# A change to a kernel

A Trainium2 kernel in raw Bass. Each change is traced through the code before it is run; then its result is given, and at the end why.

## The inputs

From the reference program:

~~~python
D_MODEL = 1024
BATCH = 1
SEQ = 512
DEPTH = 1
CHUNK = 64
Q_BLOCK = 128
HEAD_DIM = 64
N_DIFF_HEADS = 4
N_SB_HEADS = 8
DIFF_WIDTH = N_DIFF_HEADS * 2 * HEAD_DIM
SB_WIDTH = N_SB_HEADS * HEAD_DIM
MIX_WIDTH = DIFF_WIDTH + SB_WIDTH
IN_WIDTH = 3 * MIX_WIDTH
D_FF = 4 * D_MODEL
ROPE_THETA = 10000.0
NORM_EPS = 1e-6
N_MOD = 6
DEPTH_2 = 2
N_MIXERS = 2
EXPAND = 2
D_INNER = EXPAND * D_MODEL
CONV_WIDTH = 31
CONV_IN_PROJ = 3 * D_INNER
RET_HEADS = 4
RET_QK_DIM = D_MODEL // RET_HEADS
RET_V_DIM = D_INNER // RET_HEADS
RET_IN_PROJ = 2 * RET_HEADS * RET_QK_DIM + 2 * D_INNER
CHUNK_2 = 128
ROPE_BASE = 10000.0
EPS = 1e-6
N_CONV_LAYERS = (DEPTH_2 + 1) // 2
N_RET_LAYERS = DEPTH_2 // 2
_first_inputs = second_inputs
_narrow_inputs = second_inputs
M_HEADS = 8
M_DQK = 64
M_DV = 128
M_QK = M_HEADS * M_DQK
M_V = M_HEADS * M_DV
M_CONV = 4
S_HEADDIM = 64
S_INNER = D_MODEL
S_HEADS = S_INNER // S_HEADDIM
S_GROUPS = 4
S_STATE = 128
S_CONV = 4
D_FF_3 = 2752
FFN_CONV = 3
def setup_inputs(seed=0):
    out = dict(first_inputs(seed))
    for name, value in second_inputs(seed + 1).items():
        if name != "x":
            out[name + "_2"] = value
    for name, value in third_inputs(seed + 2).items():
        if name != "x":
            out[name + "_3"] = value
    return out
def setup_inputs(seed=0):
    import zlib
    import numpy as np
    out = dict(_drawn_inputs(seed))
    spreads = {}
    factors = {'mix_norm_g': 3.235, 'lambda_q1': 5.858, 'lambda_k2': 8.0, 'diff_subln_g': 4.43}
    for name, (base, spread) in spreads.items():
        noise = np.random.default_rng([zlib.crc32(name.encode()), seed]).standard_normal(out[name].shape)
        drawn = base * np.exp(spread * noise) if base else spread * noise
        out[name] = __import__('jax').numpy.asarray(drawn.astype(out[name].dtype))
    for name, factor in factors.items():
        out[name] = (out[name] * factor).astype(out[name].dtype)
    return out
~~~

## The kernel

This version passes the check below. Parts that the changes do not touch are left out, as marked.

~~~python
import math
from contextlib import ExitStack, contextmanager
import concourse.bass as bass
import numpy as np
from concourse import mybir
F32 = mybir.dt.float32
F32R = mybir.dt.float32r
I32 = mybir.dt.int32
ALU = mybir.AluOpType
ACT = mybir.ActivationFunctionType
AX_X = mybir.AxisListType.X
ds = bass.ds
P = 128
S = 512
NB = S // P
D = 1024
# ... lines 17 to 25 left out
M_HEADS, M_CONV = 8, 4
# ... lines 27 to 32 left out
EXP_AND_LOG = "natural_log_exp_and_others"
# ... lines 34 to 70 left out
def _two_pi_parts():
    rest, parts = 2.0 * math.pi, []
# ... lines 73 to 82 left out
def col(st, name, c, rows=P):
# ... lines 84 to 86 left out
def sems(nc, ctx, prefix, names):
    taken = {s.num for s in FINISHED}
    made = []
    for n in names.split():
        s = ctx.enter_context(nc.semaphore(f"{prefix}_{n}"))
        while s.num in taken:
            s = ctx.enter_context(nc.semaphore(f"{prefix}_{n}_instead_of_{s.num}"))
        made.append(s)
    CURRENT.extend(made)
    SEMS_OF.setdefault(id(ctx), []).extend(made)
    return made
# ... lines 98 to 110 left out
def meeting(nc, name):
    ctx = ExitStack()
    met, = sems(nc, ctx, name, "met")
# ... lines 114 to 142 left out
        before = meeting(nc, f"{name}{n}")
        for engine in ("sync", "gpsimd"):
# ... lines 145 to 165 left out
def load_parts(nc, st, t):
    ctx = ExitStack()
    (cleared, lam_in, heads_in, rows_in, x_in, turned, params_out, xt_turned, x_out,
     lam_done, c_in, c_act, squares_in, first_rows_in, others_in) = sems(
# ... lines 170 to 174 left out
    moves, r, st.col0 = [], 0, {}
    def place(name, vec):
        nonlocal r
        n = vec.shape[0]
        st.col0[name] = r
        full = n // P
        at = 0
        while at < full:
# ... lines 183 to 185 left out
            r, at = r + k, at + k
# ... lines 187 to 221 left out
    def _(act):
# ... lines 223 to 230 left out
        for c in range(KC):
            act.wait_ge(xt_turned, c + 1)
            act.activation(st.X[:, c, :], st.PS[:, c % 4, :], ACT.Copy).then_inc(x_out, 1)
# ... lines 234 to 278 left out
    def _(act):
        act.wait_ge(turned, 2)
        act.activation(st.params[:, P:5 * P], st.PS[:, 4, :], ACT.Copy)
        act.activation(st.params[:, 5 * P:n_rows], st.PS[:, 5, 0:tail_rows], ACT.Copy).then_inc(params_out, 1)
# ... lines 283 to 307 left out
def modulation_parts(nc, st, t, c_act, first_turned, norm_sum):
# ... lines 309 to 312 left out
    landed = sems(nc, ctx, "ada", " ".join(f"landed{s}" for s in range(N)))
    free = sems(nc, ctx, "ada", " ".join(f"free{s}" for s in range(N)))
    asked, added, by_pe, later_added, later_summed = sems(
# ... lines 316 to 324 left out
    part, credits, rest, later_v = (Part(c) for c in (ctx, *(ExitStack() for _ in range(3))))
# ... lines 326 to 437 left out
def norm_part(nc, st, name, src, width, eps, gain, shift=None, out=None, split=None, centre=False,
# ... lines 439 to 441 left out
    squared, added, rstd_in, scaled = sems(nc, ctx, name, "squared added rstd scaled")
    total, centred = sems(nc, ctx, name, "total centred") if centre else [None, None]
    silued, timed = sems(nc, ctx, name, "silued timed") if silu else [None] * 2
    hi_in, lo_in = sems(nc, ctx, name, "hi lo") if split else [None, None]
# ... lines 446 to 448 left out
    TOTAL, SUMSQ = (st.PS[:, k, :] for k in banks)
# ... lines 450 to 468 left out
    def _(act):
        act.drain()
        for c in range(n):
# ... lines 472 to 477 left out
            act.activation(sq[:, c % NSQ, :], src[c], ACT.Square).then_inc(squared, 1)
# ... lines 479 to 481 left out
        act.activation(rstd, sq[:, 0, :], ACT.Exp, scale=-0.5).then_inc(rstd_in, 1)
        def hi(c):
            if times:
                act.wait_ge(timed, c + 1)
            if shift and not silu and not out:
                act.activation(split[0][c], y[c], ACT.Identity, bias=shift[c]).then_inc(hi_in, 1)
            else:
                act.activation(split[0][c], y[c], ACT.Copy).then_inc(hi_in, 1)
        LAG = 3 if silu else 0
        for c in range(n + LAG):
            if c < n and (silu or split or shift_after):
                act.wait_ge(scaled, c + 1)
# ... lines 494 to 501 left out
    def _(dve):
# ... lines 503 to 509 left out
        dve.wait_ge(rstd_in, 1)
        b_folded = shift and not silu and not out
        def lo(c):
            dve.wait_ge(hi_in, c + 1)
            dve.scalar_tensor_tensor(split[1][c], y[c], shift[c] if b_folded else 0.0,
                                     split[0][c].bitcast(F32), ALU.add, ALU.subtract).then_inc(lo_in, 1)
        MULT, LO = 2, (5 if times else 3)
        dve.drain()
        for c in range(n + LO):
            if c < n:
                dve.scalar_tensor_tensor(y[c], src[c], gain[c], rstd, ALU.mult, ALU.mult).then_inc(scaled, 1)
# ... lines 521 to 526 left out
def first_norm_parts(nc, st, src, eps, gain, shift, hi, lo, scratch, eps_in):
    ctx = ExitStack()
    squared, added, rstd_in, scaled, hi_in, lo_in = sems(nc, ctx, "n1", "squared added rstd scaled hi lo")
# ... lines 530 to 536 left out
    def _(act):
        act.drain()
        for c in range(KC):
            if c >= 4:
                act.wait_ge(added, c - 3)
            act.activation(scratch[:, c % 4, :], src[c], ACT.Square).then_inc(squared, 1)
# ... lines 543 to 546 left out
        act.activation(rstd, scratch[:, 0, :], ACT.Exp, scale=-0.5).then_inc(rstd_in, 1)
    @apply.scalar
    def _(act):
        for c in range(KC):
            act.wait_ge(scaled, c + 1)
            act.activation(hi[c], y[c % 2], ACT.Identity, bias=shift[c]).then_inc(hi_in, 1)
    @apply.vector
    def _(dve):
        def low(c):
            dve.wait_ge(hi_in, c + 1)
            dve.scalar_tensor_tensor(lo[c], y[c % 2], shift[c], hi[c].bitcast(F32),
                                     ALU.add, ALU.subtract).then_inc(lo_in, 1)
        dve.wait_ge(rstd_in, 1)
        dve.drain()
        for c in range(KC + 2):
# ... lines 562 to 564 left out
            if c < KC:
                dve.scalar_tensor_tensor(y[c % 2], src[c], gain[c], rstd, ALU.mult, ALU.mult).then_inc(scaled, 1)
    return sums, apply, norm_sum, lambda k: (lo_in, k + 1)
class EarlyNorm:
    def __init__(self, nc, st, name, src_seg, eps, gain, split, shift=None, inner=None, scratch=19):
        self.nc, self.st, self.src, self.eps, self.gain, self.split = nc, st, src_seg, eps, gain, split
        self.shift, self.inner = shift, inner
        self.ctx = ExitStack()
        (self.raw_hi, self.raw_lo, self.squared, self.added, self.total, self.rstd_in, self.made, self.hi_in,
         self.lo_in) = sems(
# ... lines 575 to 577 left out
        if inner:
            self.mixed, self.gained, self.rescaled = sems(nc, self.ctx, name, "mixed gained rescaled")
# ... lines 580 to 590 left out
        src_seg.after = self.after_tile
# ... lines 592 to 602 left out
    def scalar(self, act):
        st, X = self.st, self.st.X
        def squares(c):
# ... lines 606 to 610 left out
            for k, out in enumerate(self.halves_of_squares(c)):
                ins = act.activation(out, X[:, c, :], ACT.Square,
                                     scale=self.inner[0][c] if self.inner and k == 0 else D ** -0.5)
            ins.then_inc(self.squared, 1)
        def raw(c):
            act.activation(self.RH[c], X[:, c, :], ACT.Copy, scale=self.gain[c]).then_inc(self.raw_hi, 1)
        act.preload_act_table_set(EXP_AND_LOG)
# ... lines 618 to 632 left out
        act.activation(self.rstd, self.acc[0], ACT.Exp, scale=-0.5).then_inc(self.rstd_in, 1)
        act.activation(self.wide, self.acc[0], ACT.Exp, scale=-0.5).then_inc(self.rstd_in, 1)
        if self.inner:
            act.activation(self.inner[2], self.acc[1], ACT.Exp, scale=-0.5).then_inc(self.rstd_in, 1)
        for c in range(8):
            act.wait_ge(self.made, c + 1)
            y = st.PS[:, 4 + c % 2, :]
            if self.shift:
                act.activation(self.split[0][c], y, ACT.Identity, bias=self.shift[c]).then_inc(self.hi_in, 1)
            else:
                act.activation(self.split[0][c], y, ACT.Copy).then_inc(self.hi_in, 1)
        for c in range(8 * bool(self.inner)):
            act.activation(X[:, c, :], X[:, c, :], ACT.Copy, scale=self.inner[3][c]).then_inc(self.gained, 1)
# ... lines 646 to 660 left out
    def vector(self, dve):
        st, X = self.st, self.st.X
# ... lines 663 to 673 left out
        dve.wait_ge(self.rstd_in, 1)
        def low(c):
            dve.wait_ge(self.hi_in, c + 1)
            dve.scalar_tensor_tensor(self.split[1][c], st.PS[:, 4 + c % 2, :], self.shift[c] if self.shift else 0.0,
                                     self.split[0][c].bitcast(F32), ALU.add, ALU.subtract).then_inc(self.lo_in, 1)
# ... lines 679 to 703 left out
    def take(self, dve, acc, freed):
        st = self.st
        dve.wait_ge(self.rstd_in, 2)
        wide = self.wide.rearrange("p (o n) -> p o n", o=1).to_broadcast([P, 2, S])
        dve.tensor_tensor(self.first, acc, wide, ALU.mult)
        dve.drain().then_inc(freed, 1)
        if self.shift:
            dve.wait_ge(self.total, self.shift_total)
            v = st.vec_sum
            dve.tensor_copy(v[:, 0:4], st.PS[:, 7, 0:4])
            dve.drain()
            parts = v[:, 0:4].rearrange("p (b n) -> p b n", n=2)
            dve.tensor_tensor(v[:, 4:6], parts[:, :, 0], parts[:, :, 1], ALU.add)
            dve.drain()
            for b in range(2):
                dve.tensor_scalar(self.first[:, b, :], self.first[:, b, :], v[:, 4 + b:5 + b], None, ALU.add)
# ... lines 720 to 734 stand in the diff
        scratch = st.spare if scratch is None else scratch
        spare = lambda k: scratch[:, k, :]
        bank = lambda k: st.PS[:, k, :]
        self.acc, self.rest, self.rest_sq = spare(0), spare(1), spare(2)
        self.sq = [spare(k) for k in ((3, 4, 5, 6, 12, 13, 14, 15) if pre else range(3, 11))]
        self.own = [spare(7), spare(9), spare(8), spare(9), spare(8), spare(9), spare(10), spare(11)]
        self.TOTAL, self.SUMSQ, self.REST = bank(4), bank(5), bank(7)
        self.pivot = self.offset = bank(6)
        self.square_mean = bank(4)
        self.rstd = bank(7) if split else spare(11)
# ... lines 745 to 756 stand in the diff
        return self.lo_in, k + 1
    def after_tile(self, dve, i, p):
        X = self.st.X
        for c in (4 * i + 2 * p, 4 * i + 2 * p + 1):
            if not 1 <= c < self.EARLY:
                continue
            dve.drain()
            if self.pre:
                dve.wait_ge(self.gained, c + 1)
                dve.tensor_tensor(self.own[0], self.own[0], self.own[c], ALU.add)
            dve.tensor_tensor(self.acc, X[:, 0, :] if c == 1 else self.acc, X[:, c, :],
                              ALU.add).then_inc(self.added, 1)
        if (i, p) == (1, 0):
            dve.wait_ge(self.pivot_in, 1)
            for c in range(self.EARLY):
                dve.tensor_tensor(X[:, c, :], X[:, c, :], self.pivot, ALU.subtract).then_inc(self.centred, 1)
    def within_tile(self, pe, i, p, k):
        if (i, p) != (1, 1):
            return
        if k == self.sums_at:
            pe.wait_ge(self.added, self.EARLY - 1)
            pe.matmul(self.TOTAL, self.st.ones, self.acc, start=True, stop=True).then_inc(self.total, 1)
        if k == self.squares_at:
            for c in range(self.squares_within):
                self.square(pe, c)
    def square(self, pe, c):
        pe.wait_ge(self.squared, c + 1)
        pe.matmul(self.SUMSQ, self.st.ones, self.sq[c], start=(c == 0 and not self.pre),
                  stop=(c == KC - 1)).then_inc(self.summed, 1)
    def tensor(self, pe):
        X, ones = self.st.X, self.st.ones
# ... lines 788 to 799 stand in the diff
        for c in (6, 7):
            self.square(pe, c)
    def scalar(self, act):
        st, X = self.st, self.st.X
        act.drain()
        if not self.pre:
            act.preload_act_table_set(EXP_AND_LOG)
        def own(c):
            act.wait_ge(*self.src.result_ready(c))
            if 3 <= c < 6:
                act.wait_ge(self.added, c - 2)
            act.activation(self.own[c], X[:, c, :], ACT.Square, scale=self.weight)
            act.drain()
            act.activation(X[:, c, :], X[:, c, :], ACT.Copy, scale=self.pre[0][c]).then_inc(self.gained, 1)
        def square(c):
            act.wait_ge(self.centred, c + 1)
            act.activation(self.sq[c], X[:, c, :], ACT.Square).then_inc(self.squared, 1)
        for c in range(self.EARLY if self.pre else 0):
            own(c)
        act.wait_ge(self.total, 1)
        act.activation(self.pivot, self.TOTAL, ACT.Copy, scale=1.0 / (self.EARLY * P)).then_inc(self.pivot_in, 1)
        for c in range(self.EARLY):
            square(c)
        for c in (6, 7) if self.pre else ():
# ... lines 824 to 829 stand in the diff
        act.activation(self.rstd, self.sq[0], ACT.Exp, scale=-0.5).then_inc(self.rstd_in, 1)
        if not self.split:
            for c in range(KC):
                act.wait_ge(self.scaled, c + 1)
                act.activation(X[:, c, :], X[:, c, :], ACT.Identity, bias=self.bias[c]).then_inc(self.hi_in, 1)
            return
        for c in range(KC):
            act.wait_ge(self.scaled, c + 1)
            act.activation(self.split[0][c], X[:, c, :], ACT.Identity, bias=self.bias[c]).then_inc(self.hi_in, 1)
        for c in range(KC):
            act.wait_ge(self.lo_in, c + 1)
            act.activation(X[:, c, :], X[:, c, :], ACT.Identity, bias=self.bias[c])
    def second_half(self, pool):
        X = self.st.X
        pool.wait_ge(self.offset_in, 1)
        pool.wait_ge(self.squared, KC)
        for c in range(self.HALF, KC):
            pool.tensor_tensor(X[:, c, :], X[:, c, :], self.rest, ALU.subtract).then_inc(self.taken_off, 1)
    def vector(self, dve):
        X = self.st.X
        dve.drain()
        for c in (6, 7):
            if self.pre:
# ... lines 853 to 867 stand in the diff
        dve.drain()
        def low(c):
            dve.wait_ge(self.hi_in, c + 1)
            dve.scalar_tensor_tensor(self.split[1][c], X[:, c, :], self.bias[c], self.split[0][c].bitcast(F32),
                                     ALU.add, ALU.subtract).then_inc(self.lo_in, 1)
        LAG = 1
        for c in range(KC + LAG):
            if c < KC:
                if c >= self.HALF:
                    dve.wait_ge(self.taken_off, c - self.HALF + 1)
                dve.scalar_tensor_tensor(X[:, c, :], X[:, c, :], self.gain[c], self.rstd,
                                         ALU.mult, ALU.mult).then_inc(self.scaled, 1)
            if c >= LAG and self.split:
# ... lines 881 to 885 left out
def split_part(nc, st, name, src, hi, lo):
    ctx = ExitStack()
    made, hi_in, lo_in = sems(nc, ctx, name, "made hi lo")
    part = Part(ctx)
    part.ready = lambda k: (lo_in, k + 1)
    @part.scalar
    def _(act):
        act.wait_ge(made, 1)
        for c in range(len(src)):
            act.activation(hi[c], src[c], ACT.Copy).then_inc(hi_in, 1)
    @part.vector
    def _(dve):
        dve.drain().then_inc(made, 1)
        for c in range(len(src)):
            dve.wait_ge(hi_in, c + 1)
            dve.tensor_tensor(lo[c], src[c], hi[c].bitcast(F32), ALU.subtract).then_inc(lo_in, 1)
# ... lines 902 to 909 left out
class Seg:
    def __init__(self, w, rhs, rounds, phases, stride=2 * TW, mode="features", row0=0, rows=D, width=TW, ready=None, pieces=None):
# ... lines 912 to 915 left out
        self.made_by = self.beside = self.beside_load = self.after = self.early = self.within = None
# ... lines 917 to 925 left out
    def posted_at(self, i, p):
        at = [q for q, ph in enumerate(self.phases) if ph.dve]
        return i * len(at) + (self.post0 + at.index(p) + 1)
    def staged_at(self, i, p):
        at = [q for q, ph in enumerate(self.phases) if ph.stages]
        return i * len(at) + (self.stage0 + at.index(p) + 1)
    def made_at(self, i, p):
        at = [q for q, ph in enumerate(self.phases) if ph.halves]
        return i * len(at) + (self.made0 + at.index(p) + 1)
# ... lines 935 to 969 left out
def weights_sems(nc, name):
    ctx = ExitStack()
    return ctx, sems(nc, ctx, name, "landed0 landed1 acc_free0 acc_free1 split_done multiplied staged posted "
                                    "taken asked made rounded pair_split")
def weights_part(st, ctx, weight_sems, steps):
# ... lines 975 to 978 left out
    for g in steps:
        if isinstance(g, Part):
# ... lines 981 to 997 left out
        before = sum((g.base + q) % 2 == slot for q in range(p))
# ... lines 999 to 1009 left out
    def among_products(pe, g, j, ks):
# ... lines 1011 to 1017 left out
        hi, lo = g.rhs
# ... lines 1019 to 1043 left out
    def _(sp):
        def seg(g):
            full, rem = divmod(g.rows, P)
            body = g.w[g.row0:g.row0 + full * P, :].rearrange("(k p) n -> p k n", p=P)
            for t, turn, slot, i, p in seg_tiles(sp, g):
# ... lines 1049 to 1052 left out
                if g.pieces:
                    for at, c0, n in g.pieces:
                        sp.dma_start(dst[:, 0:full, at:at + n], body[:, :, ds(c0, n)]).then_inc(landed[slot], 16)
# ... lines 1056 to 1064 left out
    def _(dve):
        def seg(g):
# ... lines 1067 to 1071 left out
            for t, turn, slot, i, p in seg_tiles(dve, g):
# ... lines 1073 to 1084 left out
                if ph.halves:
                    ins.then_inc(made, 1)
                    hi, lo = (h[:, ds(i * 4 + (2 * p + g.chunk0), 2), :] for h in ph.halves)
# ... lines 1088 to 1127 left out
    def _(pe):
        def seg(g):
            parts = kparts(g)
            for t, turn, slot, i, p in seg_tiles(pe, g):
# ... lines 1132 to 1136 left out
                hi, lo = g.rhs
# ... lines 1138 to 1171 left out
    def _(act):
        for s in range(SLOTS):
            act.nop().then_inc(freed[s], 1)
        def round_stage(g, ph, i, p):
            act.wait_ge(made, g.made_at(i, p))
            act.activation(ph.halves[0][:, ds(i * 4 + (2 * p + g.chunk0), 2), :], st.stage[:, g.stage_of(p), :, :],
                           ACT.Copy).then_inc(rounded, 1)
# ... lines 1179 to 1211 left out
def to_chunks(st, c0, func=ACT.Copy, scale=1.0, step=4):
# ... lines 1213 to 1228 left out
def add_to_x(st, gate=None, x_scale=1.0):
# ... lines 1230 to 1241 left out
def rope_parts(nc, st, t, tables_free, groups=((0, 4, 1), (5, 2, 6), (3, 7))):
    ctx = ExitStack()
    tables_in, rotated, by_sin, done = sems(nc, ctx, "rope", "tables_in rotated by_sin done")
# ... lines 1245 to 1276 left out
def attention_part(nc, st, rope_done, hi, lo):
    ctx = ExitStack()
    (scored, maxed, exped, weighted, turned, wt_copied, summed, squared, ss_in, rstd_in, head_out) = sems(
        nc, ctx, "diff", "scored maxed exped weighted turned wt_copied summed squared ss rstd head_out")
    z_in, logged, sp_in, joined, suffixed, a_in, pv_done, pair_out, opened, hi_in, lo_in = sems(
        nc, ctx, "stick", "z logged softplus joined suffixed a pv pair_out opened hi lo")
    later_of, first_of = (lambda h: 2 * h + 1), (lambda h: 2 * h + 2)
    DH, SH, scale = DIFF_W // P, 8, 64 ** -0.5
# ... lines 1285 to 1307 left out
    def _(pe):
# ... lines 1309 to 1318 left out
        def turn(n):
# ... lines 1320 to 1323 left out
            if qb == 1 and h:
                pe.wait_ge(rstd_in, h)
# ... lines 1326 to 1328 left out
        def weigh(n):
# ... lines 1330 to 1336 left out
            if qb == NB - 1:
                mm.then_inc(summed, 1)
# ... lines 1339 to 1415 left out
    def _(act):
# ... lines 1417 to 1442 left out
        def copy_pair(c):
            act.wait_ge(pv_done, 2 * c + 2)
            act.activation(st.A[:, 12 + c, :], S_OUT, ACT.Copy).then_inc(pair_out, 1)
# ... lines 1446 to 1454 left out
        def copy_wt(n):
            act.wait_ge(turned, n + 1)
            w = (n % NB + 1) * P
            act.activation(WT(n)[:, 0:w], TURNED[:, 0:w], ACT.Copy).then_inc(wt_copied, 1)
        def head_square(h):
            act.wait_ge(summed, h + 1)
# ... lines 1461 to 1463 left out
        def head_rstd(h):
# ... lines 1465 to 1469 left out
            act.activation(RSTD, LN, ACT.Exp, scale=-0.5).then_inc(rstd_in, 1)
        def high(c):
            if c < DH:
                act.wait_ge(head_out, c + 1)
            act.activation(hi[c], RESULT[c], ACT.Copy).then_inc(hi_in, 1)
# ... lines 1475 to 1503 left out
    def _(dve):
# ... lines 1505 to 1543 left out
        def head_norm(h):
            dve.wait_ge(rstd_in, h + 1)
            dve.scalar_tensor_tensor(st.A[:, h, :], st.A[:, h, :], st.subln, RSTD,
                                     ALU.mult, ALU.mult).then_inc(head_out, 1)
        def low(c):
            dve.wait_ge(hi_in, SPLIT.index(c) + 1)
            dve.tensor_tensor(lo[c], RESULT[c], hi[c].bitcast(F32), ALU.subtract).then_inc(lo_in, 1)
# ... lines 1551 to 1579 left out
def rotary_parts(nc, st, t, memory_free, chunk_ready):
    ctx = ExitStack()
    pos_in, angled, sine = sems(nc, ctx, "rotary", "pos angled sine")
# ... lines 1583 to 1594 left out
        act.activation(half_sin, ang, ACT.Sin, scale=0.5).then_inc(sine, 1)
# ... lines 1596 to 1629 left out
def retention_part(nc, st, t):
    ctx = ExitStack()
    decay_in, scored, decayed, pv_done, copied, squared, added, ss_in, rstd_in, normed = sems(
# ... lines 1633 to 1643 left out
    def _(pe):
# ... lines 1645 to 1660 left out
        def square_sum(h):
            pe.wait_ge(added, 3 * (h + 1))
            if h:
                pe.wait_ge(rstd_in, h)
# ... lines 1665 to 1741 left out
def gates_parts(nc, st, rows_ready):
# ... lines 1743 to 1746 left out
    part, rest = Part(ctx), Part(ExitStack())
# ... lines 1748 to 1783 left out
        act.activation(t1, t1, ACT.Exp, scale=-1.0)
# ... lines 1785 to 1787 left out
        act.activation(floor, t2, ACT.Exp, scale=-1.0).then_inc(floor_in, 1)
    @rest.tensor
    def _(pe):
        pe.wait_ge(scanned, 1)
        pe.wait_ge(floor_in, 1)
        for n, rows in enumerate((g_i, floor)):
            for b in range(NB):
                at = (n * NB + b) * M_HEADS
# ... lines 1796 to 1798 left out
def mlstm_part(nc, st, beside, rows_beside, next_beside):
    ctx = ExitStack()
    (scored, spread, exped, weighted, pv_done, kept, squared, measured, rstd_in, scaled, turned, head_out) = sems(
        nc, ctx, "ml", "scored spread exped weighted pv kept squared measured rstd scaled turned head_out")
# ... lines 1803 to 1809 left out
    at = lambda b: slice(b * P, S)
# ... lines 1811 to 1976 left out
def steps_parts(nc, st, rows_ready):
    ctx = ExitStack()
    biased, logged, rate_in, dt_in, summed, ended, decayed, turned, free, cols_in = sems(
# ... lines 1980 to 1983 left out
    part, rest = Part(ctx), Part(ExitStack())
    rest.cols_in = cols_in
# ... lines 1986 to 2026 left out
        act.activation(t1, t1, ACT.Exp, scale=-1.0)
# ... lines 2028 to 2045 left out
def mamba_inputs_part(nc, st, name, first, x_ready, banks_free):
    ctx = ExitStack()
    turned, scaled = sems(nc, ctx, name, "turned scaled")
# ... lines 2049 to 2061 left out
    def _(dve):
        for c in range(first, first + 4):
            dve.wait_ge(turned, c - first + 1)
            dve.tensor_tensor(XT[:, :, c * P:(c + 1) * P].rearrange("p b (r n) -> p b r n", r=2),
                              st.PS[:, 4 + c % 4, :].rearrange("p (b r n) -> p b r n", b=NB, r=2),
                              dt[:, :, 2 * c:2 * c + 2].unsqueeze(3).to_broadcast([P, NB, 2, 64]),
                              ALU.mult).then_inc(scaled, 1)
    return part
def mamba_parts(nc, st, b_ready, c_ready, x_done, beside):
    ctx = ExitStack()
    (bt_in, bt_kept, end_in, dec_in, cb_in, kept, late_kept, xd_in, s_in, state_in, spread, exped, weighted, pv_done,
     crossed, joined, turned, out_in, taken) = sems(
# ... lines 2074 to 2122 left out
    def _(act):
        for b in range(NC):
            act.wait_ge(bt_in, b + 1)
            act.activation(BT[b], st.PS[:, 4 + b, :], ACT.Copy).then_inc(bt_kept, 1)
        act.wait_ge(end_in, 1)
        act.activation(st.spare[:, 9, 192:256], st.PS[:, 7, 0:64], ACT.Copy).then_inc(dec_in, 1)
# ... lines 2129 to 2141 left out
    def _(act):
        act.wait_ge(s_in, 1)
        act.activation(STATE[0], S_NEW, ACT.Copy).then_inc(state_in, 1)
        for g in range(2):
            act.wait_ge(cb_in, g + 1)
            act.activation(st.A[:, 24 + g, :], scores(g), ACT.Copy).then_inc(kept, 1)
# ... lines 2148 to 2289 left out
def group_norm_parts(nc, st, src, gain, hi, lo, src_ready):
    ctx = ExitStack()
    squared, ss_in, rstd_in, scaled, hi_in, done = sems(nc, ctx, "gn", "squared ss rstd scaled hi done")
# ... lines 2293 to 2296 left out
    def _(act):
        for c in range(8):
            act.wait_ge(*src_ready(c))
            act.activation(SQ(c), src[c], ACT.Square).then_inc(squared, 1)
# ... lines 2301 to 2307 left out
    def _(act):
        act.preload_act_table_set(EXP_AND_LOG)
        for g in range(S_GROUPS):
# ... lines 2311 to 2313 left out
            act.activation(SQ(2 * g), SQ(2 * g), ACT.Exp, scale=-0.5).then_inc(rstd_in, 1)
        for c in range(8):
            act.wait_ge(scaled, c + 1)
            act.activation(hi[c], src[c], ACT.Copy).then_inc(hi_in, 1)
    @part.vector
    def _(dve):
        dve.drain()
        for c in range(8 + 3):
            if c < 8:
                dve.wait_ge(rstd_in, c // 2 + 1)
                dve.scalar_tensor_tensor(src[c], src[c], gain[c], SQ(c // 2 * 2),
                                         ALU.mult, ALU.mult).then_inc(scaled, 1)
            if c >= 3:
                dve.wait_ge(hi_in, min(c - 1, 8))
                dve.tensor_tensor(lo[c - 3], src[c - 3], hi[c - 3].bitcast(F32), ALU.subtract).then_inc(done, 1)
    return squares, part
def store_part(nc, st, out, chunk_done):
    ctx = ExitStack()
    turned, half_copied, vector_copied, scalar_copied, stored = sems(
# ... lines 2333 to 2353 left out
    def _(act):
        act.wait_ge(turned, 8)
        for b in range(2):
            act.activation(Y[:, b, half(1)], st.PS[:, 2 * b + 1, :], ACT.Copy).then_inc(scalar_copied, 1)
# ... lines 2358 to 2380 left out
def param(st, name, c, m=P):
    return st.params[0:m, ds(c + st.col0[name], 1)]
def conv_tiles(st, w, rhs, n, col0, dst, name, bias, taps, first=0):
    def dve(e, acc, i, p):
        return short_conv(st, e, st.A[:, ds(i * 4 + (dst + 2 * p), 2), :], acc, taps,
                          lambda k, b, m: param(st, f"{name}{k}", i * 4 + (2 * p + b + first)), (P, P))
    def act(e, acc, i, p):
        for b in range(2):
            x = st.A[:, ds(i * 4 + (dst + 2 * p + b), 1), :]
            ins = e.activation(x, x, ACT.Silu, bias=param(st, bias, i * 4 + (2 * p + b + first)))
        return ins
    return tiles(w, rhs, n, col0, act=act, dve=dve, order="dve+act")
def conv_module_steps(nc, st, w, rhs, rescale):
    ctx = ExitStack()
    products, half_in, begun, gate_free, pool_done, going, summed = sems(
# ... lines 2396 to 2454 left out
    def conv(e, i, p):
# ... lines 2456 to 2468 left out
        e.tensor_tensor(st.A[:, ds(i * 4 + 2 * h, 2), :], halfway, sums[:, 2:4, :], ALU.add).then_inc(summed, 2)
# ... lines 2470 to 2475 left out
    seg.beside = add_products
# ... lines 2477 to 2484 left out
def conv_norm_parts(nc, st, name, src, eps, gain, shift, times, split, conv_in):
    ctx = ExitStack()
    (pivot_in, early_summed, rest_read, rest_summed, centred_p, centred_v, squared, added, var_in, rstd_in, scaled,
     silued, timed, hi_in, lo_in) = sems(
# ... lines 2489 to 2491 left out
    EARLY, BY_POOL, HALF, RING = 10, 10, 8, 5
# ... lines 2493 to 2495 left out
    TOTAL, SUMSQ, REST = st.PS[:, 0, :], st.PS[:, 1, :], st.PS[:, 2, :]
    pivot, logs = st.spare[:, 7, :], st.spare[:, 12, :]
    pivot_v, offset, rstd, square_mean = (st.PS[:, k, :] for k in range(3, 7))
    rest, rest_sq = st.spare[:, 14, :], st.spare[:, 13, :]
# ... lines 2500 to 2504 left out
    def _(pe):
# ... lines 2506 to 2515 left out
        def square(k):
            pe.wait_ge(squared, k + 1)
            pe.matmul(SUMSQ, st.ones, ring[k % RING], start=(k == 0), stop=(k == n - 1)).then_inc(added, 1)
# ... lines 2519 to 2523 left out
        mm.then_inc(rest_summed, 1)
# ... lines 2525 to 2531 left out
    def _(act):
        act.drain()
        act.wait_ge(early_summed, 1)
        act.activation(pivot, TOTAL, ACT.Copy, scale=1.0 / (EARLY * P)).then_inc(pivot_in, 1)
        act.activation(pivot_v, TOTAL, ACT.Copy, scale=1.0 / (EARLY * P)).then_inc(pivot_in, 1)
        for k, c in enumerate(order):
# ... lines 2538 to 2543 left out
            act.activation(ring[k % RING], src[c], ACT.Square).then_inc(squared, 1)
        act.preload_act_table_set(EXP_AND_LOG)
        act.wait_ge(var_in, 1)
        act.activation(logs, square_mean, ACT.Ln, bias=st.eps_col(eps))
        act.drain()
        act.activation(rstd, logs, ACT.Exp, scale=-0.5).then_inc(rstd_in, 1)
        def silu(c):
            act.wait_ge(scaled, c + 1)
            act.activation(src[c], src[c], ACT.Silu, bias=shift[c]).then_inc(silued, 1)
        def hi(c):
            act.wait_ge(timed, c + 1)
            act.activation(split[0][c], src[c], ACT.Copy).then_inc(hi_in, 1)
# ... lines 2556 to 2566 left out
    def scale(dve, c):
        dve.scalar_tensor_tensor(src[c], src[c], gain[c], rstd, ALU.mult, ALU.mult).then_inc(scaled, 1)
# ... lines 2569 to 2571 left out
    def low(dve, c):
        dve.wait_ge(hi_in, c + 1)
        dve.scalar_tensor_tensor(split[1][c], src[c], 0.0, split[0][c].bitcast(F32), ALU.add,
                                 ALU.subtract).then_inc(lo_in, 1)
    @part.vector
    def _(dve):
# ... lines 2578 to 2585 left out
        dve.wait_ge(rest_summed, 1)
# ... lines 2587 to 2594 left out
        dve.tensor_tensor(square_mean, square_mean, rest_sq, ALU.subtract).then_inc(var_in, 1)
        for c in range(HALF):
            dve.tensor_tensor(src[c], src[c], offset, ALU.subtract)
        dve.wait_ge(rstd_in, 1)
# ... lines 2599 to 2607 left out
    def second_half(dve, i, p):
        for at_i, at_p, chunk_group in groups:
            if (at_i, at_p) == (i, p):
                for c in chunk_group:
                    dve.tensor_tensor(src[c], src[c], offset, ALU.subtract)
                dve.drain()
                for c in chunk_group:
                    scale(dve, c)
                for c in chunk_group:
                    gated(dve, c)
                for c in chunk_group:
                    low(dve, c)
# ... lines 2620 to 2624 left out
    part.second_half, part.beside = second_half, behind_first_tile
    return part
def gated_ffn_steps(nc, st, t, H, B, first_ready):
# ... lines 2628 to 2630 left out
    product_in, high_in = sems(nc, ExitStack(), "ffn3", "product high")
    blocks = [0]
    def pair(g, j0, rounds, width, ready):
# ... lines 2634 to 2647 left out
        def product(e, acc, i, p):
# ... lines 2649 to 2651 left out
            at = lambda a, b, m: a[0:m, ds(i * 2 + (j0 + b), 1), :]
            for b, m in enumerate(rows):
                e.scalar_tensor_tensor(at(val, b, m), at(val, b, m), param(st, "fvb", chunk(i, b), m),
                                       at(gate, b, m), ALU.add, ALU.mult).then_inc(product_in, 1)
# ... lines 2656 to 2659 left out
        def high(e, i, p):
            for b, m in enumerate(rows):
                e.wait_ge(product_in, i * len(rows) + (first_block + b + 1))
                c = ds(i * 2 + (j0 + b), 1)
                e.activation(B[0][0:m, c, :], val[0:m, c, :], ACT.Copy).then_inc(high_in, 1)
# ... lines 2665 to 2682 left out
def program(nc, t, out):
    ctx = ExitStack()
    st = Store()
# ... lines 2686 to 2689 left out
    with ctx:
        base = -(-nc.sbuf_base // 32) * 32
        st.Bh, st.Bl = sb("Bh", [P, KC, S], F32R), sb("Bl", [P, KC, S], F32R)
        st.spare = nc.alloc_sbuf_tensor_at("spare", [P, 2 * KC, S], F32, offset=base)
        assert nc.sbuf_base >= base + 2 * KC * S * 4
        st.X = sb("X", [P, KC, S])
        early = -(-nc.sbuf_base // 32) * 32
        st.A = sb("A", [P, 32, S])
        st.early = nc.alloc_sbuf_tensor_at("early", [P, 2 * KC, S], F32R, offset=early)
        assert nc.sbuf_base == early + 32 * S * 4
        st.raw = sb("raw", [P, 8, S])
        st.Wh, st.Wl = sb("Wh", [P, SLOTS, KC, TW], F32R), sb("Wl", [P, SLOTS, KC, TW], F32R)
        st.Hh, st.Hl = sb("Hh", [P, KC, S], F32R), sb("Hl", [P, KC, S], F32R)
        st.params = sb("params", [P, 8 * P])
        st.squares = sb("squares", [P, len(CONST_SQ), P])
        st.round_sq = sb("round_sq", [P, 3, P], F32R)
        st.ident_r, st.causal_neg_r, st.strict_neg_r = (st.round_sq[:, k, :] for k in range(3))
        st.small = sb("small", [P, 16])
        st.cols = sb("cols", [P, 128])
        mod = sb("mod", [P, 64])
        st.heads = sb("heads", [16, 8])
        st.skip, st.skip_row = sb("skip", [P, 8]), sb("skip_row", [P, S_HEADS])
        st.inv_freq = sb("inv_freq", [P, 1])
        misc = sb("misc", [P, 8])
        st.extra = sb("extra", [P, 2, S])
        st.vec = sb("vec", [P, KC, 2], F32R)
        st.vec_sum = sb("vec_sum", [P, 8])
        st.gain_3_4 = sb("gain_3_4", [P, 2 * KC])
        st.PS = ctx.enter_context(nc.psum_tensor("PS", [P, 8, S], F32))
        st.mod, st.gain = mod[:, 0:48], mod[:, 48:64]
        st.neg_lam, st.subln = misc[:, 0:1], misc[:, 1:2]
        st.eps = {1e-6: misc[:, 2:3], 1e-5: misc[:, 3:4], 1e-5 * 1e-6: misc[:, 4:5]}
        st.eps_col = lambda e: st.eps[e]
        st.sq = {n: st.squares[:, k, :] for k, n in enumerate(CONST_SQ)}
        st.ident, st.ones = st.sq["ident"], st.sq["ones"]
        st.raw_slot = lambda s: st.raw[:, 4 * s:4 * s + 4, :].rearrange("p c (h n) -> p (c h) n", h=2)
        st.stage = st.A[:, 28:32, :].rearrange("p (s b) n -> p s b n", s=2)
        A = lambda a, n: chunks(st.A, a, n)
        X = chunks(st.X, 0, KC)
        H, B = (st.Hh, st.Hl), (st.Bh, st.Bl)
        halves = lambda pair: (chunks(pair[0], 0, KC), chunks(pair[1], 0, KC))
        both = (chunks(st.Hh, 0, 8) + chunks(st.Bh, 0, 8), chunks(st.Hl, 0, 8) + chunks(st.Bl, 0, 8))
# ... lines 2732 to 2735 left out
        def first_steps():
# ... lines 2737 to 2750 left out
            beside = ((), (0, 1), (2, 3), (), (4,), (5, 6), (7,), (8, 9), (10,), (11, 12), (13,), (14, 15))
            for seg, at in ((dq, 0), (dk, 2), (dv, 4), (sq, 6), (sk, 8), (sv[0], 10), (sv[1], 11)):
                seg.beside_load = lambda sp, i, p, at=at: [load_later(sp, n) for n in beside[at + p]]
            dq.beside_load = lambda sp, i, p: mod_products.second_slot_free(sp) if p == 0 else [small_loads(sp), *(load_later(sp, n) for n in beside[1])]
# ... lines 2755 to 2760 left out
        def shift_columns():
            part = Part(ExitStack())
            @part.vector
            def _(dve):
# ... lines 2765 to 2767 left out
                dve.tensor_scalar(st.gain_3_4[:, KC:2 * KC], st.params[:, a:a + KC], D ** -0.5, None, ALU.mult)
# ... lines 2769 to 2771 left out
        def second_steps(attention, done):
# ... lines 2773 to 2776 left out
            for q in range(FF1 // D):
                up = tiles(t["w_ff1"][0], H, 4, q * D, act=staged_copy(st, ACT.Relu),
# ... lines 2779 to 2781 left out
                ffn += [up, tiles(t["w_ff2"][0], B, 4, 0, row0=q * D, dve=add_to_x(st, st.mod[:, 40:48]),
# ... lines 2783 to 2787 left out
            def rescale(pool):
                pool.wait_ge(norm4.rstd_in, 3)
# ... lines 2790 to 2800 left out
            conv_out = [tiles(t["conv_w_out_2"][0], rhs, 4, 0, row0=n * D, dve=add_to_x(st),
                              ready=lambda k, n=n: norm5.ready(8 * n + k)) for n, rhs in enumerate((H, B))]
            conv_out[0].after, conv_out[0].beside = norm5.second_half, norm5.beside
# ... lines 2804 to 2816 left out
        w3 = t["w_in_3"][0]
# ... lines 2818 to 2820 left out
        at_xbc = at_z + D
        at_dt = at_xbc + 2 * D
        at_ga = at_dt + S_HEADS
        at_gb = at_ga + D
        def two_gates(e, acc, i, p):
            e.activation(st.A[0:M_HEADS, 24, :], acc[0:M_HEADS, 0, :], ACT.Copy)
            return e.activation(st.A[0:M_HEADS, 25, :], acc[GATE_ROWS:GATE_ROWS + M_HEADS, 0, :], ACT.Copy)
        def third_steps():
# ... lines 2829 to 2833 left out
            def to_parts(e, acc, i, p):
# ... lines 2835 to 2837 left out
                hi = st.Bh[:, ds(i * 4 + 2 * p, 2), :]
                e.tensor_copy(hi, g)
                e.drain()
                return e.tensor_tensor(st.Bl[:, ds(i * 4 + 2 * p, 2), :], g, hi.bitcast(F32), ALU.subtract)
            def to_a(e, acc, i, p):
                return e.tensor_tensor(st.A[:, ds(i * 4 + (8 + 2 * p), 2), :], st.A[:, 2 * p:2 * p + 2, :],
                                       gated_o(2)(i, p), ALU.mult)
            rw, ro = t["ret_w_in_2"][0], t["ret_w_out_2"][0]
            gate0 = tiles(rw, H, 4, 4096, act=gate, dve=to_parts)
            gate1 = tiles(rw, H, 4, 4096 + D, act=gate, dve=to_a)
            second = split_part(nc, st, "rs", A(8, 8), *halves(H))
            out0 = tiles(ro, B, 4, 0, dve=add_to_x(st), ready=gate0.result_ready)
            out1 = tiles(ro, H, 4, 0, row0=D, dve=add_to_x(st), ready=second.ready)
            norm7_8 = CentredNorm(nc, st, "n78", out1, 1e-5, pcols("in_ln_g_3", 8), pcols("in_ln_b_3", 8), halves(H),
# ... lines 2852 to 2863 stand in the diff
            for b in range(2):
                ins = e.activation(held_z[b], acc[:, b, :], ACT.Copy)
            return ins
        first_z = tiles(w3, H, 1, at_z, act=hold_z)
        first_z.among = first_z.own_banks = True
        def fourth_steps():
            def times_h(e, s, acc, i, p):
                return e.tensor_tensor(s, s, st.A[:, ds(i * 4 + (17 + 2 * p), 2), :], ALU.mult)
            def gated(e, acc, i, p):
                return e.tensor_tensor(st.A[:, ds(i * 4 + (8 + 2 * p), 2), :], acc,
                                       st.A[:, ds(i * 4 + 2 * p, 2), :], ALU.mult)
            def o_tiles(first, n):
                def sigmoid(e, acc, i, p):
# ... lines 2877 to 2879 left out
                seg = Seg(w3, H, 1, [Phase(at_o + (first + p) * TW, sigmoid, dve, halves=B) for p in range(n)])
# ... lines 2881 to 2888 left out
            def dt_row(e, acc, i, p):
                return e.activation(st.extra[0:S_HEADS, 1, :], acc[0:S_HEADS, 0, :], ACT.Copy)
            waiting = [st.spare[:, 8:10, :], st.spare[:, 10:12, :], st.spare[:, 2:4, :], st.A[:, 29:31, :]]
            def wait_for_sigmoid(e, acc, i, p):
                return e.activation(waiting[2 * i + p], acc, ACT.Copy)
# ... lines 2894 to 2901 left out
            ga = tiles(w3, H, 4, at_ga, act=wait_for_sigmoid)
            dt_rows = tiles(w3, H, 1, at_dt, width=S_HEADS, act=dt_row, order="gate")
# ... lines 2904 to 2906 left out
            values = conv_tiles(st, w3, H, 4, at_xbc, 16, "sc", "s_conv_b_3", S_CONV)
            keys, queries = ([conv_tiles(st, w3, H, 1, at_xbc + D + (2 * k + n) * TW, 24 + 4 * k + 2 * n, "sc",
# ... lines 2909 to 2923 left out
        def fifth_steps():
# ... lines 2925 to 2929 left out
            def first_chunks():
                part = Part(ExitStack())
                activated, times = sems(nc, part.ctx, "z0", "activated times")
# ... lines 2933 to 2950 left out
            z = Seg(w3, H, 1, [Phase(at_z + (1 + p) * TW, silu, times_y) for p in range(3)])
            gb = [tiles(w3, H, 2, at_gb + 2 * n * TW, act=to_chunks(st, 4 * n, ACT.Sigmoid)) for n in range(2)]
# ... lines 2953 to 2957 left out
            ffn[0].beside = ln1.beside
            ln2 = CentredNorm(nc, st, "l2", ffn[-1], 1e-5, pcols("ln2_g_3", 8), pcols("ln2_b_3", 8),
                              scratch=st.A[:, 16:28, :])
            return [
                z0, z, y_squares, gb[0], y_norm, gb[1],
                p_b, w_out, ln1.part, *ffn, ln2.part,
                store_part(nc, st, out, lambda c: (ln2.hi_in, c + 1))]
# ... lines 2965 to 2971 left out
def kernel(**inputs):
# ... lines 2973 to 2980 left out
    out = nc.dram_tensor("out", (1, S, D), F32, kind="ExternalOutput").ap()
# ... lines 2982 to 2984 left out
~~~

## The check

Each version is built for the chip and then run in the instruction-level simulator with its race detector on. The run must end, and the outputs must be finite and agree with the reference within bounds. A version can fail by a data race, a semaphore race, a deadlock, NaN or inf, wrong values, a read of memory that it has not written, or a refusal by the build. The simulator fills memory that was never written with NaN and refuses most reads of bytes that still belong to an earlier tile.

## Change 1, to the kernel above

~~~diff
--- before.py
+++ after.py
@@ -720,15 +720,16 @@
         dve.drain().then_inc(self.made, 1)
         return self.first
 class CentredNorm:
-    EARLY, HALF = 6, 4
+    EARLY, HALF = 6, 2
     def __init__(self, nc, st, name, src_seg, eps, gain, bias, split=None, pre=None, scratch=None):
         self.st, self.src, self.gain, self.bias, self.split, self.pre = st, src_seg, gain, bias, split, pre
         self.eps = eps * pre[1] if pre else eps
         self.ctx = ExitStack()
         (self.added, self.total, self.pivot_in, self.centred, self.squared, self.rest_summed, self.offset_in,
-         self.summed, self.var_in, self.rstd_in, self.taken_off, self.scaled, self.hi_in, self.lo_in) = sems(
+         self.summed, self.var_in, self.rstd_in, self.taken_off, self.scaled, self.hi_in, self.lo_in,
+         self.rest_squared, self.offset_kept) = sems(
             nc, self.ctx, name, "added total pivot centred squared rest_summed offset summed var rstd taken_off "
-                                "scaled hi lo")
+                                "scaled hi lo rest_squared offset_kept")
         if pre:
             self.gained, = sems(nc, self.ctx, name, "gained")
             self.weight = eps ** 0.5
@@ -745,12 +746,13 @@
         src_seg.after = self.after_tile
         src_seg.within = self.within_tile
         self.sums_at, self.squares_at, self.squares_within = (5, None, 0) if pre else (3, 7, 3)
+        self.at = (0, 0) if pre else (0, 1)
         self.part = Part(self.ctx)
         self.part.scalar(self.scalar)
         self.part.vector(self.vector)
         self.part.tensor(self.tensor)
         if split:
-            self.beside = lambda pool, i, p: self.second_half(pool) if isinstance(i, int) and (i, p) == (0, 0) else None
+            self.beside = lambda pool, i, p: self.second_half(pool) if isinstance(i, int) and (i, p) == self.at else None
         else:
             self.part.gpsimd(self.second_half)
     def ready(self, k):
@@ -788,12 +790,15 @@
         within = self.squares_within if self.src.rows > 7 * P else 0
         if self.pre:
             pe.matmul(self.SUMSQ, ones, self.own[0], start=True, stop=False)
-        for c in range(within, self.EARLY):
+        before_rest = self.EARLY if self.split else 3
+        for c in range(within, before_rest):
             self.square(pe, c)
         for c in (6, 7):
             pe.wait_ge(self.centred, c + 1)
             mm = pe.matmul(self.REST, ones, X[:, c, :], start=(c == 6), stop=(c == 7))
         mm.then_inc(self.rest_summed, 1)
+        for c in range(before_rest, self.EARLY):
+            self.square(pe, c)
         if self.pre:
             for k in (6, 7):
                 pe.matmul(self.SUMSQ, ones, self.own[k], start=False, stop=False)
@@ -824,6 +829,11 @@
             own(c)
         for c in (6, 7):
             square(c)
+        act.wait_ge(self.rest_summed, 1)
+        act.activation(self.rest_sq, self.REST, ACT.Square, scale=1.0 / D).then_inc(self.rest_squared, 1)
+        act.activation(self.offset, self.REST, ACT.Copy, scale=1.0 / D).then_inc(self.offset_kept, 1)
+        if self.pre:
+            act.preload_act_table_set(EXP_AND_LOG)
         act.wait_ge(self.var_in, 1)
         act.activation(self.sq[0], self.square_mean, ACT.Ln, bias=st.eps_col(self.eps))
         act.drain()
@@ -853,15 +863,13 @@
                 dve.wait_ge(self.gained, c + 1)
             dve.tensor_tensor(X[:, c, :], X[:, c, :], self.pivot, ALU.subtract).then_inc(self.centred, 1)
         dve.wait_ge(self.rest_summed, 1)
-        dve.tensor_scalar(self.rest, self.REST, 1.0 / D, None, ALU.mult)
-        dve.drain()
-        dve.tensor_tensor(self.rest_sq, self.rest, self.rest, ALU.mult)
-        dve.tensor_copy(self.offset, self.rest).then_inc(self.offset_in, 1)
-        dve.drain()
+        dve.tensor_scalar(self.rest, self.REST, 1.0 / D, None, ALU.mult).then_inc(self.offset_in, 1)
+        dve.wait_ge(self.rest_squared, 1)
         dve.wait_ge(self.summed, KC)
         dve.scalar_tensor_tensor(self.square_mean, self.SUMSQ, 1.0 / D, self.rest_sq, ALU.mult, ALU.max)
         dve.drain()
         dve.tensor_tensor(self.square_mean, self.square_mean, self.rest_sq, ALU.subtract).then_inc(self.var_in, 1)
+        dve.wait_ge(self.offset_kept, 1)
         for c in range(self.HALF):
             dve.tensor_tensor(X[:, c, :], X[:, c, :], self.offset, ALU.subtract)
         dve.wait_ge(self.rstd_in, 1)
@@ -2852,12 +2860,13 @@
                                   pre=(pcols("final_norm_2", 8), 1e-6))
             gate_rows = tiles(w3, H, 1, at_i, width=GATE_ROWS + M_HEADS, act=two_gates, order="gate",
                               ready=norm7_8.ready, pieces=[(GATE_ROWS * n, at_i + n * M_HEADS, M_HEADS) for n in range(2)])
-            gate_rows.beside = norm7_8.beside
+            convolved = conv_tiles(st, w3, H, 4, 0, 0, "mc", "m_conv_b_3", M_CONV)
+            convolved.beside = norm7_8.beside
             gates, gates_rest = gates_parts(nc, st, gate_rows.all_staged)
             return [
                 gate0, gate1, second, out0, out1, norm7_8.part,
                 gate_rows, gates,
-                conv_tiles(st, w3, H, 4, 0, 0, "mc", "m_conv_b_3", M_CONV),
+                convolved,
                 tiles(w3, H, 4, at_v, mode="tokens", act=to_heads(st)), gates_rest]
         held_z = [st.spare[:, 6, :], st.extra[:, 1, :]]
         def hold_z(e, acc, i, p):
~~~

### Trace

1. Hunks in order.
 - `HALF` goes from 4 to 2. Two semaphores are added per norm, `rest_squared` and `offset_kept`.
 - `self.at` is (0, 0) with `pre` and (0, 1) without; with `split` it decides when `second_half` runs on gpsimd.
 - PE: the squares are cut at `before_rest` (6 with `split`, 3 without). The REST matmuls (bank 7) come between the two loops.
 - ACT: after `square(6)` and `square(7)` it waits on `rest_summed`, writes `rest_sq` (scratch 2) and `offset` (bank 6), and with `pre` preloads the exp/log tables.
 - DVE: writes only `rest` (scratch 1), then waits for `rest_squared`, `summed` and later `offset_kept`.
 - `norm7_8.beside` moves from `gate_rows` to `convolved`.

2. HALF=2. Pool runs `range(2, 8)`, six increments of `taken_off`. DVE subtracts chunks 0 and 1 itself. In the scale loop `taken_off, c - self.HALF + 1` is 1 at c=2, 3 at c=4 and 6 at c=7. The total matches, and no chunk is subtracted twice or missed.

3. Can Pool overwrite chunks 2 and 3 while they are still read? Their readers are ACT `square(c)` and, with `pre`, ACT `own(c)`. Pool waits `squared` >= 8, and ACT issues all eight squares after the `own` calls. The REST matmuls read only X[6] and X[7]; `rest_summed` precedes the DVE write of `rest`, whose increment is `offset_in`. Pool waits for that too, so the wider range stays ordered.

4. PE order. With `split` the first loop is `range(within, 6)`, the second is `range(6, 6)`, and 6, 7 follow: the same as before. Without `split` (`ln2`) there are two cases. With `within` = 3 the first loop is empty and the second takes 3, 4, 5. With `within` = 0 the loops take 0 to 2 and 3 to 5. Either way c=0 carries `start` and c=7 carries `stop`. REST sits between them in bank 7, while SUMSQ is bank 5. The Trainium skill says a start flag clears bits in its own 2 KiB bank only, so the open group in bank 5 keeps its sum.

5. Does the new ACT wait make a cycle? ACT has issued squares 0 to 7 before `act.wait_ge(self.rest_summed, 1)`. PE needs at most `squared` 6 and `centred` 7 and 8 before REST. DVE makes `centred` 7 and 8 from the pivot, and with `pre` after `gained` 7 and 8, which ACT issues before its squares. DVE then waits `rest_squared`, which ACT gives without `var_in`. `summed` >= 8 comes from PE, and ACT afterwards waits `var_in`. The chain is acyclic.

6. `rest_sq`: ACT squares REST/D, giving the square of the mean, the value that DVE formerly formed. DVE waits `rest_squared` before its `ALU.max`. The following subtraction, separated by a drain, reads the same buffer. No name lacks a writer.

7. `offset` in bank 6 was `pivot`. Can ACT overwrite it while DVE still subtracts the pivot? The last pivot readers, chunks 6 and 7, increment `centred`; PE waits 7 and 8 before REST, and ACT waits `rest_summed`. DVE reads the new value only after `offset_kept`. Write and reads are ordered both ways.

8. Removed DVE drains: one stood between writing `rest` and reading it, another before `rest_sq` was read. DVE no longer reads `rest`, and `rest_sq` now crosses engines by semaphore. Pool gets `rest` by `offset_in`, attached to the producer. Nothing else used those drains.

9. Bank 7: after `rest_summed` >= 1, ACT reads REST twice and DVE reads it in `dve.tensor_scalar(self.rest, self.REST, ...)`. Nothing orders these reads. No byte is written, so values are not at stake in an access-by-access race. The Trainium skill nevertheless says ScalarE and VectorE reads of one bank and quadrant collide on silicon, reads against reads included. Whether the check's detector reports a pair of reads is not settled by the printed lines, so this stays the main open risk.

10. Later bank 7 write: with `split`, ACT writes `rstd` into bank 7 after `var_in`. The DVE read of REST comes before the DVE drain that precedes `var_in`, and ACT's own reads complete before `rest_squared` and `offset_kept`. The skill calls the ACT queue strict FIFO. ACT writing `rstd` after `var_in` cannot meet the DVE read of REST.

11. Operands: an ACT read from PSUM to SBUF and an ACT read from PSUM to fp32 PSUM are legal for that engine. `scale=1.0 / D` is an immediate. The `scalar_tensor_tensor` has one PSUM tensor input (SUMSQ), and `rest_sq` is SBUF. The preload with `pre` comes after Square and Copy and before Ln and Exp, so the tables suit them.

12. Moved `beside`. `gate_rows` needs `norm7_8.ready`, hence `lo_in`, hence `taken_off` from Pool. Pool now gives it at tile (0, 0) of `convolved`, after its share of `gate_rows` and of `gates`. `gate_rows` is one round of one phase, so `convolved` (0, 0) is the second weight tile. With a slot index alternating by two it takes the slot freed by the last tile of `out1`, which precedes the norm. Pool can therefore reach it without `gate_rows` being multiplied. Whether `gates` has a Pool body is left out; the shown bodies are scalar and tensor ones.

13. `ln1` uses `ffn[0].beside` at (0, 1), likewise the second tile after the norm. Its slot was freed by `w_out`'s last tile. The phase list of `ffn[0]` is left out; the `product` code combining gate and value suggests at least two phases. The integer guard still selects one call, so `taken_off` is not doubled.

14. Semaphore count: two more for each norm. The total allocated is in left-out lines, and `sems` avoids numbers in `FINISHED`; nothing printed shows the supply exhausted.

15. The riskiest new access is ACT and DVE reading bank 7 together; for data it is harmless, since the only later writer is behind `var_in`. Next is the later Pool subtraction, reached through a slot already free. No certain fault is found, so the forecast is a pass, with the bank reads as the leading alternative.

Verdict before the run: it passes the check (chance of passing: 66 in 100).

### Result

The version failed with a data race.

~~~text
PsumBankConflict: PSUM bank conflict (core 0): Activation READ(PS) and the earlier DVE READ(PS) both use PSUM bank 7, partitions 0-31, and nothing orders them: the earlier instruction is DVE instruction #1274 and engine Activation is only synchronized with DVE instructions through #1273.
Prior Instruction I-14880 : DVE TensorScalarPtr wait:S[n78_rest_summed]>=1 out=[dt.float32@spare_49_set+512:[[8192, 128], [1, 512]]] in=[dt.float32@PS_set+3584:[[4096, 128], [1, 512]], 0.0009765625] op0=AluOpType.mult reverse0=False op1=AluOpType.bypass reverse1=False apply_transpose=False is_tensor_scalar_addr=False is_scalar_tensor_tensor=False is_tensor_tensor_scan=False negate_second_output=False  update:S[n78_offset]++1
Current Instruction I-11711 : ACT Activation wait:S[n78_rest_summed]>=1 out=[dt.float32@spare_49_set+1024:[[8192, 128], [1, 512]]] in=[dt.float32@PS_set+3584:[[4096, 128], [1, 512]], 0, 0.0009765625, 0] func=ActivationFunctionType.Square  update:S[n78_rest_squared]++1
~~~

## Trying a fix

Step 9 found this: ACT I-11711 (`Square`) and DVE I-14880 (`tensor_scalar`, instruction #1274) both wait only on `n78_rest_summed` and read bank 7. I-14880 increments `n78_offset`, so waiting on `offset_in` orders both ACT reads after it, for all `CentredNorm` instances.

~~~diff
--- before.py
+++ after.py
@@ -830,5 +830,5 @@
         for c in (6, 7):
             square(c)
-        act.wait_ge(self.rest_summed, 1)
+        act.wait_ge(self.offset_in, 1)
         act.activation(self.rest_sq, self.REST, ACT.Square, scale=1.0 / D).then_inc(self.rest_squared, 1)
         act.activation(self.offset, self.REST, ACT.Copy, scale=1.0 / D).then_inc(self.offset_kept, 1)
~~~

DVE's read completes before `offset_in` rises, and that read already waits for PE's `rest_summed`, so ACT remains ordered after the matmuls too. DVE waits for `rest_squared` only after issuing that read, so no cycle arises. Pool's wait on the same count is unaffected, and no semaphore is added. The remaining risk is a fault hidden behind this one, chiefly the moved `beside` call, whose surroundings are partly left out. Chance of passing: 84 in 100.

The patched version passed the check.

The pass confirms that one wait orders both ACT reads of `REST` after DVE's read; the patched version was not run on a chip. This cures the fault and gives up only the overlap of those reads, while ACT still forms `rest_sq` and `offset`. The pass also covers the moved `beside` call and `HALF` of 2, though neither was tested alone. ACT could instead read `self.rest`, which already holds `REST` times `1.0 / D`, after the same wait and without that scale.

## Why change 1 failed

The Trainium skill's PSUM page decides it: two engines on one bank and quadrant collide, reads against reads included. Before the change DVE alone read `REST`, and ACT went on to `act.wait_ge(self.var_in, 1)`. On a chip, reads that overlap raise `PSUM_COLLISION` and mostly return wrong data; whether these two would overlap there was not run.

The trace in hindsight. Step 9 found the pair, "Nothing orders these reads", and cited the right rule, then left it as "the main open risk": it held that "values are not at stake" because no byte is written, and that the printed lines did not settle whether the detector reports two reads. The stated check names a data race and does not mention PSUM banks, so the second doubt was open; but the rule includes reads against reads, so the hazard itself was already decided. Step 15 repeated the error with "for data it is harmless": colliding readers mostly get wrong data.

Steps 12 and 13 rest the Pool order on guessed slot use and on a phase list that is left out; they prove little, though the patched version keeps those lines and passes.

Steps 3 and 5 misstate the ACT order with `pre`: ACT runs `own` 0 to 5, then squares 0 to 5, and only then `own` and `square` for chunks 6 and 7, so not all `own` calls come before all squares. Their conclusions stand, because squares 6 and 7 still follow every `own` call, and `gained` 7 and 8 do not wait on `centred` 7 or 8. Step 3 also leaves DVE out of the readers of chunks 2 and 3: `after_tile` reads them for `acc` and for the pivot subtraction, but before the `centred` counts on which the squares wait.

To carry over. When a change gives a second engine an access to a PSUM bank and quadrant that another engine also uses, look for a wait, or a chain of waits, that orders one access after the other; without one even two reads conflict, though neither writes.
